# A change to a kernel

A Trainium2 kernel in Tile. Each change is traced through the code before it is run; then its result is given, and at the end why.

## The inputs

From the reference program:

~~~python
D_MODEL = 1024
BATCH = 1
SEQ = 1024
DEPTH = 1
CHUNK = 64
N_META = 16
EPS = 1e-6
POOL_GROUPS = 4
POOL_WINDOWS = (2, 4, 8, 16)
POOL_WIDTH = D_MODEL // 4
POOL_GDIM = POOL_WIDTH // POOL_GROUPS
CONV_WIDTH = D_MODEL // 4
CONV_KSIZE = 31
FOX_HEADS = 8
FOX_HEAD_DIM = 64
FOX_WIDTH = FOX_HEADS * FOX_HEAD_DIM
Q_BLOCK = 128
N_BRANCH = 3
IN_SPLITS = (POOL_WIDTH, CONV_WIDTH, CONV_WIDTH, FOX_WIDTH, FOX_WIDTH, FOX_WIDTH, FOX_HEADS, N_BRANCH * D_MODEL)
N_IN = sum(IN_SPLITS)
N_GROUPS = 4
EXPERTS_PER_GROUP = 4
N_EXPERTS = N_GROUPS * EXPERTS_PER_GROUP
TOP_K = 2
EXPERT_HIDDEN = D_MODEL // 4
MAX_STREAM_OFFSET = 4096
D_RNN = D_MODEL
LRU_BLOCK_W = 256
LRU_BLOCKS = D_RNN // LRU_BLOCK_W
CONV_W = 4
LRU_C = 8.0
MLA_HEADS = 16
V_HEAD = D_MODEL // MLA_HEADS
QK_NOPE = 64
QK_ROPE = 32
QK_HEAD = QK_NOPE + QK_ROPE
Q_LORA = 768
KV_LORA = 256
ROPE_THETA = 10000.0
N_BRANCH_2 = 2
IN_SPLITS_2 = (D_RNN, D_RNN, Q_LORA, KV_LORA, QK_ROPE, N_BRANCH_2 * D_MODEL)
def setup_inputs(seed=0):
    out = dict(first_inputs(seed))
    for name, value in second_inputs(seed + 1).items():
        if name != "x":
            out[name + "_2"] = value
    return out
def setup_inputs(seed=0):
    import zlib
    import numpy as np
    out = dict(_drawn_inputs(seed))
    spreads = {}
    factors = {'router_g_b': 3.791,
     'router_e_b': 6.258,
     'lru_ba_2': 54.642,
     'lru_bx_2': 33.655,
     'q_a_g_2': 4.033,
     'kv_a_g_2': 3.708,
     'q_norm_g_2': 4.871,
     'k_norm_g_2': 4.809,
     'router_group_b_2': 17.303,
     'router_expert_b_2': 13.926}
    for name, (base, spread) in spreads.items():
        noise = np.random.default_rng([zlib.crc32(name.encode()), seed]).standard_normal(out[name].shape)
        drawn = base * np.exp(spread * noise) if base else spread * noise
        out[name] = __import__('jax').numpy.asarray(drawn.astype(out[name].dtype))
    for name, factor in factors.items():
        out[name] = (out[name] * factor).astype(out[name].dtype)
    return out
~~~

## The kernel

This version passes the check below. Parts that the changes do not touch are left out, as marked.

~~~python
from contextlib import ExitStack
import numpy as np
import concourse.bass as bass
import concourse.tile as tile
from concourse import mybir
from concourse._compat import with_exitstack
F32 = mybir.dt.float32
F32R = mybir.dt.float32r
BF = mybir.dt.bfloat16
I32 = mybir.dt.int32
AF = mybir.ActivationFunctionType
OP = mybir.AluOpType
# ... lines 13 to 15 left out
T = 1024
D = 1024
NM = 16
# ... lines 19 to 32 left out
class Side:
# ... lines 34 to 36 left out
    def add(self, tag, gen, after=-1):
        self.q.append((tag, gen, after))
    def step(self):
        tag, gen, _ = self.q[0]
        try:
            v = next(gen)
# ... lines 43 to 61 left out
class Lay:
    def __init__(self, NP, caps, order, small):
# ... lines 64 to 67 left out
        self.MS = self.most()
# ... lines 69 to 71 left out
    def most(self):
        best = 0
        for last in range(self.NP - 1, self.E):
            low = self.caps[last] + 1 if last >= self.NP else 0
            f = {0: 0}
            for p in range(last + 1):
                c, g = self.caps[p], {}
                least = low if p >= self.NP else 0
                for blocks in range(0, 9):
                    rows = max(least, c + 1 + 128 * (blocks - 1)) if blocks else least
                    if rows > T or (blocks == 0 and rows > c):
                        continue
                    for b, n in f.items():
                        k = b + blocks
                        if n + rows <= 2 * T and n + rows < g.get(k, 1 << 30):
                            g[k] = n + rows
# ... lines 88 to 90 left out
class Kern:
    def __init__(self, ctx, tc, A, out, dbg=None):
        self.ctx, self.tc, self.A, self.out, self.dbg_out = ctx, tc, A, out, dbg or {}
# ... lines 94 to 97 left out
        self.slab = ent(tc.tile_pool(name="slab", bufs=1))
# ... lines 99 to 107 left out
        return self.slab.tile([128, SLOT], dt, name="s4", tag="s4", bufs=42)
    def h(self, dt=F32):
        return self.slab.tile([128, 512], dt, name="s2", tag="s2", bufs=8)
# ... lines 111 to 116 left out
        return self.slab.tile([128, n], dt, name=f"{tag}{n}", tag=f"{tag}{n}", bufs=bufs)
# ... lines 118 to 161 left out
        ve, gp, A = self.ve, self.gp, self.A
# ... lines 163 to 214 left out
    def rstd_a(self, ss, n, width, rows=128):
        v, q = self.s(width)[:rows], self.s(width)[:rows]
# ... lines 217 to 228 left out
    def rstd(self, ss, n, width, rows=128):
        return self.rstd_b(*self.rstd_a(ss, n, width, rows))
# ... lines 231 to 266 left out
    def attn_max(self, H, half):
        qA, kA, KM, off = H["qA"], H["kA"], H["KM"], H["sh"]
        b1, b2 = (off + 384, off + 896) if off else (512, 1024)
        mx = self.MX[half][H["n"] % 2]
        for ii in range(4):
            i = 4 * half + ii
            end = off + 128 * (i + 1)
            ch = [(0, min(b1, end), 0)]
            if end > b1:
                ch.append((b1, min(b2, end), min(b1, end - 256)))
            if end > b2:
                ch.append((b2, end, end - 256))
# ... lines 279 to 307 left out
    def attn_stream(self, units, side, lag=2):
        pend, later = [], []
        def pv(it):
            H, U, half, j, rows, c, pf, first, last = it
# ... lines 312 to 314 left out
            self.mm(o[:66, c:], H["v"](j)[:rows], pf[:rows, c:], first, last and not c)
# ... lines 316 to 323 left out
        for u, (tag, geth, half) in enumerate(units):
            side.unit = u
            side.ensure(tag)
            H = geth()
# ... lines 328 to 330 left out
            U = {}
            for n, j in enumerate(order):
                diag = j >= 4 * half
                start = 128 * j - sh - q0
                rows = min(128, q0 + 512 + sh - 128 * j)
# ... lines 336 to 339 left out
                ksl = slice(128 * j, 128 * j + rows)
                qsl = slice(q0 + c, q0 + 512)
                for i, (k, q, K) in enumerate(H["P"]):
                    self.mm(s[:rows, c:], k[:K, ksl], q[:K, qsl], i == 0,
                            i == len(H["P"]) - 1 and not (diag and H["mT"] is not None))
                if diag and H["mT"] is not None:
                    e = min(start + 128, 512)
                    self.mm(s[:rows, c:e], self.idb[:rows, :rows], H["mT"][:rows, 128 + c - start:128 + e - start],
# ... lines 348 to 350 left out
                self.ac.activation(pf[:rows, c:], s[:rows, c:], AF.Exp)
                if diag and H["mT"] is None:
                    self.ac.activation(pf[64:128, start:start + 64], self.zb[64:128, 0:1].to_broadcast([64, 64]), AF.Copy)
                pend.append((H, U, half, j, rows, c, pf, n == 0, n == len(order) - 1))
# ... lines 355 to 368 left out
    def pair_stream(self, units, side, lag):
        pend, later, blk = [], [], 0
        def pv(it):
            Hs, U, half, j, rows, c, pf, first, last = it
# ... lines 373 to 375 left out
            for hh, H in enumerate(Hs):
                self.te.matmul(o[64 * hh:64 * hh + 64, c:], H["v"](j)[:rows], pf[:rows, hh, c:],
# ... lines 378 to 386 left out
        for u, (tag, geth, half) in enumerate(units):
# ... lines 388 to 390 left out
            H = Hs[0]
# ... lines 392 to 395 left out
            for n, j in enumerate(order):
                diag = j >= 4 * half
                start = 128 * j - sh - q0
                rows = min(128, q0 + 512 + sh - 128 * j)
                c = max(0, start)
                ext = 256 - (512 - c) if 64 < 512 - c < 256 else 0
                ksl = slice(128 * j, 128 * j + rows)
                qsl = slice(q0 + c - ext, q0 + 512)
                pf = self.t()[:, :1024].rearrange("p (h q) -> p h q", h=2)
                for hh, H in enumerate(Hs):
                    s = self.p()
                    for i, (k, q, K) in enumerate(H["P"]):
                        self.mm(s[:rows, c - ext:], k[:K, ksl], q[:K, qsl], i == 0,
                                i == len(H["P"]) - 1 and not (diag and H["mT"] is not None))
                    if diag and H["mT"] is not None:
                        e, z = min(start + 128, 512), c - ext
                        self.mm(s[:rows, z:e], self.idb[:rows, :rows], H["mT"][:rows, 128 + z - start:128 + e - start],
                                False, True)
                    self.ac.activation(pf[:rows, hh, c:], s[:rows, c:], AF.Exp)
# ... lines 415 to 422 left out
                elif n == 1:
                    U["acc"] = acc = self.t()[:, :1024].rearrange("p (h q) -> p h q", h=2)
                    eng.tensor_copy(acc[:, :, :c], prev[:, :, :c])
                    eng.tensor_tensor(acc[:rows, :, c:], prev[:rows, :, c:], pf[:rows, :, c:], op=OP.add)
                    prev = None
                else:
                    eng.tensor_tensor(acc[:rows, :, c:], acc[:rows, :, c:], pf[:rows, :, c:], op=OP.add)
                pend.append((Hs, U, half, j, rows, c, pf, n == 0, n == len(order) - 1))
# ... lines 431 to 465 left out
        A = self.A
# ... lines 467 to 501 left out
    def u_one(self):
        A, te, ac, ve = self.A, self.te, self.ac, self.ve
# ... lines 504 to 556 left out
        def rest():
            ss = self.s(4)
            for i in range(4):
                self.sumsq(xs[4 + i][:, :D], ss[:, i:i + 1])
                if i % 2:
                    yield
            r = self.rstd(ss, D, 4)
            for i in range(4):
                ve.tensor_scalar(xs[4 + i][:, :D], xs[4 + i][:, :D], r[:, i:i + 1], None, op0=OP.mult)
                if i % 2:
                    yield
            ps = self.p()
            for k in range(8):
                te.transpose(ps[:, k * NM:(k + 1) * NM], mt[:NM, k * 128:(k + 1) * 128], self.idn[:NM, :NM])
            for k in range(8):
                pk = ps[:, k * NM:(k + 1) * NM]
                ac.activation(self.uh[k][:, 0:NM], pk, AF.Copy, scale=g[:, k:k + 1])
                ve.scalar_tensor_tensor(self.ul[k][:, 0:NM], pk, g[:, k:k + 1], self.uh[k][:, 0:NM],
                                        op0=OP.mult, op1=OP.subtract)
            yield
            for k in range(8):
                ps = self.p()
                for i in range(4):
                    te.transpose(ps[:, i * 128:(i + 1) * 128], xs[4 + i][:, k * 128:(k + 1) * 128], self.idn)
                evac(k, ps, 1)
                if k % 4 == 3:
                    yield
        z = rest()
        for _ in v:
            next(z, None)
    def v_one(self):
        A, ve, ac = self.A, self.ve, self.ac
# ... lines 589 to 595 left out
        for grp, bs in ((0, (1, 2, 3)), (1, (1, 2, 3)), (0, (0,)), (1, (0,)), (0, (4, 5, 6, 7, 8)), (1, (4, 5, 6, 7, 8))):
            nc_, a = (264, 8) if grp == 0 else (256, 0)
            for b in bs:
                rows = 128 if b < 8 else NM
                cs = slice(b * 128, b * 128 + rows)
                p0 = self.p()
                for k in range(8):
# ... lines 603 to 605 left out
                    for u, w in ((uh, wh), (uh, wl), (ul, wh)):
                        f, e = k == 0 and u is uh and w is wh, k == 7 and u is ul
                        self.mm(p0[:rows, :nc_], u, w[:, o:o + nc_], f, e)
                o = (b % 2) * 528 + grp * 264
                hv = V[b // 2][:rows, o:o + 264].rearrange("p (h c) -> p h c", h=4)
                pv = p0[:rows, a:a + 256].rearrange("p (h c) -> p h c", h=4)
                ac.activation(hv[:, :, 0:64], pv, AF.Copy)
                self.gp.tensor_copy(hv[:, :, 64:66], self.one16[:rows, 0:4, :])
                if grp == 0:
                    ve.tensor_add(fg[:rows, b, :], p0[:rows, 0:8], bf[:rows, :])
# ... lines 616 to 619 left out
    def forget(self):
# ... lines 621 to 635 left out
        for b in range(9):
            rows = 128 if b < 8 else NM
            ps = self.p()
            self.te.transpose(ps[:8, :rows], lfv[:rows, b, :], self.idn[:rows, :rows])
            c0 = b * 128
            ac.activation(fr[:8, c0:c0 + rows], ps[:8, :rows], AF.Copy, scale=-1.0)
        F = self.t()
        on = self.t()
# ... lines 644 to 683 left out
        for _ in range(2):
# ... lines 685 to 703 left out
    def prep_one(self, KQ, SE, h, half, Hs):
# ... lines 705 to 707 left out
        if half == 0:
            qA, qB, kA, kB = SE[h % 2]
            H = Hs[h] = dict(n=h, qA=qA, qS=qB, kA=kA, kS=kB, KM=66, KF=67, sh=NM, ad=AD1, mQ=self.mQ1, mT=self.mT1,
# ... lines 711 to 716 left out
        H = Hs[h]
# ... lines 718 to 731 left out
    def make_ys(self):
        self.ys = {}
        z = self.t()
        self.ve.memset(z, 0.0)
        for lay in self.lays:
            ys = self.ys[lay.E] = self.d([lay.RB + lay.MS * 128, D], F32, f"ys{lay.E}")
            for b in range(lay.MS):
                if b % 3 == 0:
                    yield
                self.sy.dma_start(ys[lay.RB + b * 128:lay.RB + (b + 1) * 128, :], z[:, :D])
    def attn_one(self):
# ... lines 743 to 761 left out
        for pr in range(4):
            if pr == 2:
                self.LD, self.LS = 1, 1
                SE[0] = self.sets(64, 67)
                for half in range(2):
                    for _ in prep(0, half):
                        pass
# ... lines 769 to 783 left out
    def attn_units(self, heads, prep, Hs, done):
# ... lines 785 to 791 left out
        for n, h in enumerate(heads):
            def geth(h=h, end=n == len(heads) - 1):
                H = Hs[h]
# ... lines 795 to 809 left out
    def pair_units(self, pairs, prep, Hs, done):
# ... lines 811 to 816 left out
        def ready(n, hs):
            late = []
            def go(x):
# ... lines 820 to 824 left out
                late.append([PUT, *x[1:]])
                return max(v, 0)
            for half in range(2):
                for g, tag in [(prep(h, half), None) for h in hs] + [
                        (mx(h, half), (n, half) if h % 2 else None) for h in hs]:
                    for v in g:
                        if v < 0:
                            late.append([PUT, g, tag])
                            break
                        yield v
                        for x in late:
                            x[0] -= 1
                        if late and late[0][0] <= 0:
                            v = go(late.pop(0))
                            if v:
                                yield v
            while late:
                yield -1
                go(late.pop(0))
# ... lines 844 to 859 left out
        A, ac, ve = self.A, self.ac, self.ve
# ... lines 861 to 893 left out
        A, ac, ve, cw = self.A, self.ac, self.ve, self.cw
# ... lines 895 to 943 left out
        A, ac, ve = self.A, self.ac, self.ve
# ... lines 945 to 982 left out
    def merge_one(self):
# ... lines 984 to 991 left out
        def branch(W, o, ys, nk, g, first, m):
            pa, pb = self.ytile(W, o, ys, nk)
# ... lines 994 to 1017 left out
        for _ in zero:
            pass
# ... lines 1020 to 1033 left out
    def ytile(self, W, o, ys, nk):
        wh, wl = W
        pa, pb = self.p(), self.p()
        for k in range(nk):
            ks = slice(o + k * 128, o + k * 128 + 128)
            for w, j in ((wh, 0), (wh, 1), (wl, 0)):
                f, e = k == 0 and w is wh and j == 0, k == nk - 1 and w is wl
                self.mm(pa, w[:, ks], ys[k][j][:, 0:512], f, e)
                self.mm(pb, w[:, ks], ys[k][j][:, 512:1024], f, e)
# ... lines 1043 to 1065 left out
    def mix_out(self, resid, g_ffn, lay, tag, kept=None):
        ac, ve, te = self.ac, self.ve, self.te
        E = lay.E
# ... lines 1069 to 1072 left out
        vs = self.d([T, D], F32, "vs" + tag)
# ... lines 1074 to 1079 left out
        def router(todo):
            vs = []
            for i, h, r in todo:
# ... lines 1083 to 1089 left out
                vs.append(vT)
            yield
            ps = self.p()
            n = len(vs) * 128
            for j, vT in enumerate(vs):
# ... lines 1095 to 1097 left out
            vs = vT = None
# ... lines 1099 to 1143 left out
        rest = []
        def evac(i, p0, p1):
# ... lines 1146 to 1172 left out
            self.gp.dma_start(vs[rs, :], v[:, :D])
# ... lines 1174 to 1178 left out
        for i in range(G, 8):
# ... lines 1180 to 1184 left out
            for k in range(8):
# ... lines 1186 to 1190 left out
                if i == 7 and k == 3:
                    ch = self.choose(L, lay, 4, 7, R_)
# ... lines 1193 to 1204 left out
            if i == 4:
                R_ = self.route_new(lay)
# ... lines 1207 to 1210 left out
            if i == 5:
                ch = self.choose(L, lay, 0, 4, R_)
# ... lines 1213 to 1219 left out
        for _ in todo:
            pass
        c7 = self.choose(L, lay, 7, 8, R_)
        next(ev)
        next(c7)
        self.LS, self.LD = 0, 6 * lay.NP - 1
# ... lines 1226 to 1231 left out
        return vs, self.route(L, lay, R_, tag)
    def choose(self, L, lay, t0, t1, R):
        ac, ve, te = self.ac, self.ve, self.te
        W = 192
        E, n = lay.E, t1 - t0
        EG = E // 4
        arena, at = self.t(), [0]
# ... lines 1239 to 1272 left out
            ve.tensor_tensor(R["A"][:, k, ts, :].rearrange("p t (g j) -> p t g j", g=4),
                             ohg[:, :, :, None].to_broadcast([128, n, 4, EG]),
                             ohs[k][:, :, None, :].to_broadcast([128, n, 4, EG]), op=OP.mult)
# ... lines 1276 to 1284 left out
        bt = self.slab.tile([128, 2 * SLOT], BF, name="s4", tag="s4", bufs=42)
# ... lines 1286 to 1294 left out
            ve.tensor_tensor(C2[:, k, :, 1, :], R["A"][:, k, ts, :], bc(self.tid[:, ts], E), op=OP.mult)
# ... lines 1296 to 1302 left out
    def route_new(self, lay):
        E, sm, ve, gp = lay.E, self.slab, self.ve, self.gp
# ... lines 1305 to 1325 left out
        for src, dst in ((self.io[:, :E], R["kb"]), (pm, R["kc"])):
            gp.tensor_scalar(dst, src, float(-lay.NP), -131072.0, op0=OP.add, op1=OP.mult)
# ... lines 1328 to 1330 left out
        while p < E:
            q = p
            while q < E and lay.caps[q] == lay.caps[p]:
                q += 1
            gp.memset(R["cap"][:, p:q], float(lay.caps[p]))
            gp.tensor_scalar(R["base"][:, p:q], self.io[:, p:q], float(-p), float(lay.caps[p]),
                             op0=OP.add, op1=OP.mult)
            gp.tensor_scalar(R["base"][:, p:q], R["base"][:, p:q], float(lay.base[p]), None, op0=OP.add)
            p = q
        return R
    def route(self, L, lay, R, tag):
        ve, te = self.ve, self.te
        E, W, sm = lay.E, 192, self.slab
# ... lines 1344 to 1367 left out
        r = dict(lay=lay, idx=idx)
        R["ix"] = None
        r["gen"] = self.route_rest(L, lay, R, tag, r, tr, ar, bt)
        return r
    def route_rest(self, L, lay, R, tag, r, tr, ar, bt):
        ac, ve, te, gp = self.ac, self.ve, self.te, self.gp
        E, MS, RB = lay.E, lay.MS, lay.RB
# ... lines 1375 to 1394 left out
        for _ in range(4):
# ... lines 1396 to 1402 left out
        for _ in range(4):
# ... lines 1404 to 1408 left out
        at = self.t()
# ... lines 1410 to 1433 left out
        slot = sm.tile([128, 16], I32, name="slot", tag="slot", bufs=1)
        ve.tensor_copy(slot, sl)
        nr = sm.tile([128, 1], I32, name="nr", tag="nr", bufs=1)
        ve.tensor_copy(nr, tab[:, 3, E - 1:E])
        yield
        ve.tensor_scalar(sl, sl, float(-RB), None, op0=OP.add)
        floor(sl, 128, lb)
        ve.scalar_tensor_tensor(sl, lb, -128.0, sl, op0=OP.mult, op1=OP.add)
        yield
        C1 = self.t()[:, :16 * MS].rearrange("p (a b) -> p a b", b=MS)
        C2 = self.t(BF)[:, :32 * MS].rearrange("p (a c b) -> p a c b", c=2, b=MS)
        ve.tensor_tensor(C1, self.io[:, None, :MS].to_broadcast([128, 16, MS]),
                         lb[:, :, None].to_broadcast([128, 16, MS]), op=OP.is_equal)
        ac.activation(C2[:, :, 0, :], C1, AF.Copy, scale=self.pcol[:, 0:1])
        ve.tensor_tensor(C2[:, :, 1, :], C1, self.tid[:, :, None].to_broadcast([128, 16, MS]), op=OP.mult)
        C1 = None
        yield
        R1 = self.slab.tile([128, 2 * SLOT], BF, name="s4", tag="s4", bufs=42)[:, :2048]
        R1 = R1.rearrange("p (a b) -> p a b", b=128)
        for h in range(2):
            ve.tensor_tensor(R1[:, 8 * h:8 * h + 8], self.io[:, None, :128].to_broadcast([128, 8, 128]),
                             sl[:, h * 8:h * 8 + 8, None].to_broadcast([128, 8, 128]), op=OP.is_equal)
            yield
        for _ in range(4):
            yield
        ps = self.p()
        for a in range(16):
            te.matmul(ps[:, :2 * MS], R1[:, a, :], C2[:, a].rearrange("p c b -> p (c b)"), start=a == 0, stop=a == 15)
        C2 = R1 = None
        ixf = mk(MS)
        ve.tensor_copy(ixf, ps[:, :MS])
        ve.scalar_tensor_tensor(ixf, ps[:, MS:2 * MS], 128.0, ixf, op0=OP.mult, op1=OP.add)
        lix = sm.tile([128, MS], I32, name="lix", tag="lix", bufs=1)
        ve.tensor_copy(lix, ixf)
        ps = None
        yield
        cw = sm.tile([128, 16], F32, name="cw", tag="cw", bufs=1)
        dg = mk(32).rearrange("p (t g) -> p t g", g=4)
        ve.tensor_tensor(dg, L[:, :, 0:4], R["gm"][:, :, None].to_broadcast([128, 8, 4]), op=OP.subtract)
        ac.activation(dg, dg, AF.Exp)
        pg, d, q = (mk(8) for j in range(3))
        ve.tensor_reduce(pg, dg, axis=AX.X, op=OP.add)
        ve.reciprocal(pg, pg)
        ve.tensor_sub(d, R["m2"], R["m1"])
        ac.activation(d, d, AF.Exp)
        ve.tensor_scalar(q, d, 1.0, None, op0=OP.add)
        ve.reciprocal(q, q)
        ve.tensor_mul(cw[:, 0:8], pg, q)
        ve.tensor_mul(cw[:, 8:16], cw[:, 0:8], d)
        yield
        cmp = self.t()[:, :MS * E].rearrange("p (a b) -> p a b", b=E)
        ve.tensor_tensor(cmp, tab[:, 3, None, :].to_broadcast([128, MS, E]),
                         self.io[:, :MS, None].to_broadcast([128, MS, E]), op=OP.is_le)
        ei, p4 = mk(MS), mk(1)
        ve.tensor_reduce(ei, cmp, axis=AX.X, op=OP.add)
        ve.tensor_scalar(ei, ei, float(E - 1), None, op0=OP.min)
        yield
        wf = mk(6 * MS).rearrange("p (m c) -> p m c", c=6)
        ve.tensor_scalar(p4, self.pcol, 4.0, None, op0=OP.mult)
        for kk in range(6):
            ve.tensor_scalar(wf[:, :, kk], ei, 512.0 if kk < 4 else 256.0, float(kk) if kk < 4 else 128.0 * (kk - 4),
                             op0=OP.mult, op1=OP.add)
        ve.tensor_scalar(wf[:, :, 0:4], wf[:, :, 0:4], p4, None, op0=OP.add)
        ve.tensor_scalar(wf[:, :, 4:6], wf[:, :, 4:6], self.pcol, None, op0=OP.add)
        wi = sm.tile([128, MS, 6], I32, name="wi" + tag, tag="wi" + tag, bufs=1)
        ve.tensor_copy(wi, wf)
        r.update(slot=slot, nr=nr, lix=lix, cw=cw, wi=wi)
    def plan_moe(self, w1, w3, w2, lay, box):
        a1 = w1.rearrange("e (p kk k) h -> e kk p (k h)", kk=4, k=2)
        a3 = w3.rearrange("e (p kk k) h -> e kk p (k h)", kk=4, k=2)
        a2 = w2.rearrange("e (k p) d -> e k p d", k=2)
        lo, hi, al = (lambda t: t[:, 0:512]), (lambda t: t[:, 512:1024]), (lambda t: t[:, 0:1024])
        val = {}
        def src(a, p, k):
            if p < lay.NP:
                return a[p, k]
            def go(dst):
                if p not in val:
                    val.clear()
                    val[p] = self.nc.values_load(
                        box["r"]["idx"][0:1, 2, p:p + 1], engines=[mybir.EngineType.SP], min_val=0, max_val=lay.E - 1)
                self.sy.dma_start(dst, a[bass.ds(val[p], 1), k].rearrange("o p f -> (o p) f"))
            return go
        for p in lay.order:
            for kk in range(4):
# ... lines 1519 to 1525 stand in the diff
        ys = self.ys[lay.E]
        X, Hn, HT, XG, WK = {}, {}, {}, {}, {}
        def gather(b):
            XG[b] = []
            for j, (s, n) in enumerate(lay.units(b)):
                x = self.t()
                gp.indirect_dma_start(out=x[:n, :D], out_offset=None, in_=vs,
                                      in_offset=bass.IndirectOffsetOnAxis(ap=r["idx"][:n, j, b:b + 1], axis=0))
                XG[b].append((x[:n], self.idn[:n, :n], s, n))
        def xT(b):
            X[b] = []
            for x, idn, s, n in XG.pop(b):
                if n <= small:
                    xx = self.t(F32R)[:, :16 * n].rearrange("p (k j n) -> p k j n", k=8, j=2)
                    ps = self.p()
                    for k in range(8):
                        te.transpose(ps[:, k * n:(k + 1) * n], x[:, k * 128:(k + 1) * 128], idn)
                    pv = ps[:, :8 * n].rearrange("p (k n) -> p k n", k=8)
                    ac.activation(xx[:, :, 0, :], pv, AF.Copy)
                    ve.tensor_sub(xx[:, :, 1, :], pv, xx[:, :, 0, :])
                    X[b].append((xx, None, s, n))
                    continue
                xh, xl = self.t(F32R), self.t(F32R)
                m = 512 // n
                for q in range(0, 8, m):
                    ps, w = self.p(), min(m, 8 - q) * n
                    for k in range(q, min(q + m, 8)):
                        te.transpose(ps[:, (k - q) * n:(k - q + 1) * n], x[:, k * 128:(k + 1) * 128], idn)
                    sl = slice(q * n, q * n + w)
                    ac.activation(xh[:, sl], ps[:, :w], AF.Copy)
                    ve.tensor_sub(xl[:, sl], ps[:, :w], xh[:, sl])
                X[b].append((xh, xl, s, n))
        def up(b):
            U = X.pop(b)
            P = [self.p() for _ in U]
            for kk in range(4):
                wh, wl = self.w()
                next(gen, None)
                for k in range(2):
                    for ps, (xh, xl, s, n) in zip(P, U):
                        c = 2 * kk + k
                        if xl is None:
                            ops = [(xh[:, c].rearrange("p j n -> p (j n)"), w) for w in (wh, wl)]
                        else:
                            ops = [(x[:, c * n:(c + 1) * n], w) for x, w in ((xh, wh), (xh, wl), (xl, wh))]
                        m = 2 * n if xl is None else n
                        for j, (x, w) in enumerate(ops):
                            rhs = w[:, :1024].rearrange("p (w k h) -> p w k h", w=2, k=2)[:, :, k, :]
                            te.matmul(ps[:m].rearrange("p (w h) -> p w h", w=2), x, rhs,
                                      start=c == 0 and j == 0, stop=c == 7 and j == len(ops) - 1)
            Hn[b] = []
            for ps, (_, xl, s, n) in zip(P, U):
                h = self.h()
                if xl is None:
                    ac.activation(h[:n], ps[n:2 * n], AF.Copy)
                    ve.tensor_add(h[:n], ps[:n], h[:n])
                    ac.activation(h[:n, 0:256], h[:n, 0:256], AF.Silu)
                    ve.tensor_mul(h[:n, 256:512], h[:n, 0:256], h[:n, 256:512])
                else:
                    ac.activation(h[:n, 0:256], ps[:n, 0:256], AF.Silu)
                    ve.tensor_mul(h[:n, 256:512], h[:n, 0:256], ps[:n, 256:512])
                Hn[b].append((h, s, n))
        def hT(b):
            HT[b] = []
            for h, s, n in Hn.pop(b):
                ps = self.p()
                for k in range(2):
                    te.transpose(ps[:, k * n:(k + 1) * n], h[:n, 256 + k * 128:256 + (k + 1) * 128], self.idn[:n, :n])
                t = self.h(F32R)
                tv = t.rearrange("p (k j n) -> p k j n", k=2, j=2)[:, :, :, :n]
                if n <= small:
                    tv = t[:, :4 * n].rearrange("p (k j n) -> p k j n", k=2, j=2)
                pv = ps[:, 0:2 * n].rearrange("p (k n) -> p k n", k=2)
                ac.activation(tv[:, :, 0, :], pv, AF.Copy)
                ve.tensor_sub(tv[:, :, 1, :], pv, tv[:, :, 0, :])
                t = tv
                HT[b].append((t, s, n))
        def down(b):
            W = WK.pop(b)
            for t, s, n in HT.pop(b):
                p0, p1 = self.p(), self.p()
                for k in range(2):
                    wh, wl = W[k]
                    if n <= small:
                        m, ops = 2 * n, [(t[:, k].rearrange("p j n -> p (j n)"), w) for w in (wh, wl)]
                    else:
                        hh, hl = t[:, k, 0, :], t[:, k, 1, :]
                        m, ops = n, ((hh, wh), (hh, wl), (hl, wh))
                    for j, (a, w) in enumerate(ops):
                        f, e = k == 0 and j == 0, k == 1 and j == len(ops) - 1
                        self.mm(p0[:m], a, w[:, 0:512], f, e)
                        self.mm(p1[:m], a, w[:, 512:1024], f, e)
                y = self.t()
                for ps, o in ((p0, 0), (p1, 512)):
                    if n <= small:
                        ac.activation(y[:n, o:o + 512], ps[n:2 * n], AF.Copy)
                        ve.tensor_add(y[:n, o:o + 512], ps[:n], y[:n, o:o + 512])
                    else:
                        ac.activation(y[:n, o:o + 512], ps[:n], AF.Copy)
                gp.dma_start(ys[s:s + n, :], y[:n, :D])
        O = lay.order
        gen = r.pop("gen")
        gather(O[0])
        gather(O[1])
        self.LS = MLP
        self.w_ahead()
        self.LS, self.LD = MLS, MLD[lay.E]
        xT(O[0])
        for i, b in enumerate(O):
            if i + 2 < len(O):
                gather(O[i + 2])
            if i + 1 < len(O):
                xT(O[i + 1])
# ... lines 1639 to 1648 stand in the diff
                down(O[i - 1])
        hT(O[-1])
        down(O[-1])
        return ys
    def moe_rest(self, r, vs, ys, w1, w3, w2):
        ac, ve, te, gp = self.ac, self.ve, self.te, self.gp
        lay = r["lay"]
        g1 = w1.rearrange("e (p kk k) h -> (e p kk) (k h)", kk=4, k=2)
        g3 = w3.rearrange("e (p kk k) h -> (e p kk) (k h)", kk=4, k=2)
        g2 = w2.rearrange("e r d -> (e r) d")
        def gather(dst, src, ix):
            gp.indirect_dma_start(out=dst, out_offset=None, in_=src,
                                  in_offset=bass.IndirectOffsetOnAxis(ap=ix, axis=0))
        n = r["n"]
        with self.tc.For_i(0, n, 1) as i:
            ix, wx = self.s(1, I32, tag="lx", bufs=1), self.s(6, I32, tag="lw", bufs=1)
            ve.tensor_copy(ix, r["lix"][:, bass.ds(i, 1)])
            ve.tensor_copy(wx, r["wi"][:, bass.ds(i, 1), :].rearrange("p o c -> p (o c)"))
            x = self.t()
            gather(x[:, :D], vs, ix[:, 0:1])
            xh, xl = self.t(F32R), self.t(F32R)
            for q in range(2):
                ps = self.p()
                for k in range(4):
                    kk = 4 * q + k
                    te.transpose(ps[:, k * 128:(k + 1) * 128], x[:, kk * 128:(kk + 1) * 128], self.idn)
                self.split(ps, xh[:, q * 512:q * 512 + 512], xl[:, q * 512:q * 512 + 512])
            ps = self.p()
            for kk in range(4):
                st, wh, wl = self.t(), self.t(F32R), self.t(F32R)
                gather(st[:, 0:512], g1, wx[:, kk:kk + 1])
                gather(st[:, 512:1024], g3, wx[:, kk:kk + 1])
                self.split(st[:, :D], wh[:, :D], wl[:, :D])
                for k in range(2):
                    ks = slice((2 * kk + k) * 128, (2 * kk + k) * 128 + 128)
                    for a, w in ((xh, wh), (xh, wl), (xl, wh)):
                        te.matmul(ps.rearrange("p (w h) -> p w h", w=2), a[:, ks],
                                  w[:, :1024].rearrange("p (w k h) -> p w k h", w=2, k=2)[:, :, k, :],
                                  start=kk == 0 and k == 0 and a is xh and w is wh,
                                  stop=kk == 3 and k == 1 and a is xl)
            h = self.h()
            ac.activation(h[:, 0:256], ps[:, 0:256], AF.Silu)
            ve.tensor_mul(h[:, 256:512], h[:, 0:256], ps[:, 256:512])
            ps = self.p()
            for k in range(2):
                te.transpose(ps[:, k * 128:(k + 1) * 128], h[:, 256 + k * 128:256 + (k + 1) * 128], self.idn)
            t = self.h(F32R)
            self.split(ps[:, 0:256], t[:, 0:256], t[:, 256:512])
            p0, p1 = self.p(), self.p()
            for k in range(2):
                st, wh, wl = self.t(), self.t(F32R), self.t(F32R)
                gather(st[:, :D], g2, wx[:, 4 + k:5 + k])
                self.split(st[:, :D], wh[:, :D], wl[:, :D])
                hh, hl = t[:, k * 128:k * 128 + 128], t[:, 256 + k * 128:256 + k * 128 + 128]
                for a, w in ((hh, wh), (hh, wl), (hl, wh)):
                    f, e = k == 0 and a is hh and w is wh, k == 1 and a is hl
                    self.mm(p0, a, w[:, 0:512], f, e)
                    self.mm(p1, a, w[:, 512:1024], f, e)
            y = self.t()
            ac.activation(y[:, 0:512], p0, AF.Copy)
            ve.tensor_copy(y[:, 512:1024], p1)
            self.sy.dma_start(ys[bass.ds(i * 128 + lay.RB, 128), :], y[:, :D])
    def fetch(self, i, r, ys):
        t = []
        for k in range(2):
            y = self.t()
            self.gp.indirect_dma_start(out=y[:, :D], out_offset=None, in_=ys,
                                       in_offset=bass.IndirectOffsetOnAxis(
                                           ap=r["slot"][:, 8 * k + i:8 * k + i + 1], axis=0))
            t.append(y)
        return t
    def combine(self, i, r, t):
        h = self.hk[i]
        for k in range(2):
            self.ve.scalar_tensor_tensor(h[:, :D], t[k][:, :D], r["cw"][:, 8 * k + i:8 * k + i + 1], h[:, :D],
                                         op0=OP.mult, op1=OP.add)
        return h
    def plan_two(self):
        A = self.A
        wk = A["w_in_2"][0].rearrange("(k p) c -> p k c", p=128)
# ... lines 1729 to 1763 left out
    def join(self, r, ys):
        A, ve, ac, te = self.A, self.ve, self.ac, self.te
# ... lines 1766 to 1768 left out
        for i in range(AH):
            F[i] = self.fetch(i, r, ys)
# ... lines 1771 to 1782 left out
        late = []
        def flush():
            while late:
                sumsq(*late.pop(0))
        def first():
            for i in range(8):
# ... lines 1789 to 1795 left out
                late.append((h[:, :D], ss[:, c:c + 1]))
# ... lines 1797 to 1800 left out
                late.append((y0[:, :D], ss[:, 2 + c:3 + c]))
                X[i] = y0
                h = y0 = y1 = None
                if i + AH < 8:
                    F[i + AH] = self.fetch(i + AH, r, ys)
# ... lines 1806 to 1877 left out
        for _ in range(6):
# ... lines 1879 to 1913 left out
        A, ac, ve = self.A, self.ac, self.ve
# ... lines 1915 to 2039 left out
        A, ac, ve, lt = self.A, self.ac, self.ve, self.lt
# ... lines 2041 to 2087 left out
        A, ac, ve = self.A, self.ac, self.ve
# ... lines 2089 to 2196 left out
    def q_kv(self):
# ... lines 2198 to 2202 left out
        pend, at = [], []
# ... lines 2204 to 2311 left out
        for ip, _ in enumerate(query(0)):
# ... lines 2313 to 2316 left out
        for _ in stage1(0, self.w(), S, early):
            pass
        b = stage2(0, S)
        for _ in query(1):
# ... lines 2321 to 2354 left out
        def rest(h0=h0, k=stage2(3, prev)):
            yield from h0
            yield from k
        a = b = h0 = None
        self.kv_last = rest()
# ... lines 2360 to 2367 left out
    def prep_two(self, RW, SE, h, half, Hs):
        ac, ve = self.ac, self.ve
        pr, hh = divmod(h, 2)
        if half == 0:
            qA, qB, kA, kB = SE[h % 4]
            H = Hs[h] = dict(n=h, qA=qA, qB=qB, kA=kA, kB=kB, KM=96, KF=97, sh=0, ad=AD2, mQ=None, mT=None,
                             P=((kA, qA, 97), (kA, qB, 96), (kB, qA, 96)))
            def v(j, o=66 * h):
                return self.v2[j][:, o:o + 64]
            H["v"] = v
        H = Hs[h]
        sl = slice(half * 512, half * 512 + 512)
        raw = RW[(pr, half)]
        for src, a, b in ((raw[0], "kA", "kB"), (raw[1], "qA", "qB")):
            ps = self.p()
            for i in range(4):
                o = i * 192 + hh * 96
                self.te.transpose(ps[:96, i * 128:(i + 1) * 128], src[:, o:o + 96], self.idn)
            if a == "kA":
                ve.tensor_copy(H[a][:96, sl], ps[:96])
                ve.tensor_sub(H[b][:96, sl], ps[:96], H[a][:96, sl])
            else:
                ac.activation(H[a][:96, sl], ps[:96], AF.Copy, scale=self.qcol[:96])
                ve.scalar_tensor_tensor(H[b][:96, sl], ps[:96], self.qcol[:96], H[a][:96, sl],
                                        op0=OP.mult, op1=OP.subtract)
            yield 550
        raw = None
        if hh:
            del RW[(pr, half)]
            if pr < 7:
                self.raw_two(RW, pr + 1, half)
    def attn_two(self):
        ve, gp = self.ve, self.gp
        self.ms = self.d([8, 128, T], F32, "ms")
        Y, (Hs, RW, SE), RL = {}, self.a2, self.RL2
        self.a2 = self.RL2 = None
        def done(half, pv, acc, c):
            if half == 0:
                Y[c] = (self.t(), [])
            y, accs = Y[c]
            self.ac.activation(y[:, half * 512:half * 512 + 512], pv, AF.Copy)
            accs.append(acc)
            if not half:
                if c == 7:
                    self.mix_ahead(range(6))
                return ()
            Y.pop(c)
            ya, g1 = self.t(), self.t()
            self.sy.dma_start(ya[:, :T], self.yas[c])
            self.sy.dma_start(g1[:, :T], self.g1s[c])
            def fin():
                self.attn_norm(y, RL[c % 2][1], y)
                if c == 0:
                    self.dbg("yb2", y[:, :T])
                ve.tensor_tensor(y[:, :T], y[:, :T], g1[:, :T], op=OP.mult)
                gp.tensor_tensor(y[:, :T], y[:, :T], ya[:, :T], op=OP.add)
                gp.dma_start(self.ms[c], y[:, :T])
            return self.attn_tail(accs, RL[c % 2], fin)
        self.pair_units(8, lambda h, half: self.prep_two(RW, SE, h, half, Hs), Hs, done)
        self.v2 = None
    def run(self):
        A = self.A
        l1, l2 = self.lays = (
            Lay(2, [192] * 9 + [128] * 7, [0, 1, 9, 2, 10, 3, 4, 11, 5, 12, 6, 13, 7, 14, 8, 15], 64),
            Lay(3, [128] * 3 + [192] + [128] * 3 + [96] * 4 + [80] * 6 + [64] * 10 + [48] * 5, list(range(32)), 0))
        b1, b2 = {}, {}
        self.plan_one()
        self.plan_moe(A["exp_w1"][0], A["exp_w3"][0], A["exp_w2"][0], l1, b1)
        self.plan_two()
        self.plan_moe(A["w_gate_2"][0], A["w_up_2"][0], A["w_down_2"][0], l2, b2)
        self.consts()
        self.u_one()
        self.dbg("uT0", self.uh[0].bitcast(F32)[:, NM:NM + T])
        self.attn_one()
        self.LD, self.LS = 3, 1
        self.dbg("yc0", self.ycs[0])
        self.conv_pool_in()
        self.mix_load(A["router_g"][0], A["router_e"][0], A["router_g_b"][0], A["router_e_b"][0],
                      A["norm2_g"][0], 16)
        self.merge_one()
        self.uh = self.ul = None
        vs, b1["r"] = self.mix_out(A["x"][0], A["norm2_g"][0], l1, "1")
        def gains():
            self.fg = (self.bcast(A["final_g"], D, self.t()), self.col(A["norm_mix_g_2"][0], 8))
        ys = self.moe(b1["r"], vs, gains)
        self.moe_rest(b1["r"], vs, ys, A["exp_w1"][0], A["exp_w3"][0], A["exp_w2"][0])
        self.LS, self.LD = 1, 3
        self.join(b1["r"], ys)
        self.lru()
        self.LD, self.LS = 2, 2
        self.latents()
        self.LD, self.LS = 5, 3
        self.mix_load(A["router_group_w_2"][0], A["router_expert_w_2"][0], A["router_group_b_2"][0],
                      A["router_expert_b_2"][0], A["norm_ffn_g_2"][0], 32)
        self.q_kv()
        self.attn_two()
        kept = self.d([T, D], F32, "kept")
        vs, b2["r"] = self.mix_out(self.x2, A["norm_ffn_g_2"][0], l2, "2", kept)
        def rows():
# ... lines 2467 to 2474 stand in the diff
            self.sy.dma_start(self.out[0][i * 128:(i + 1) * 128, :], h[:, :D])
            if i + 6 < 8:
                F[i + 6] = self.fetch(i + 6, b2["r"], ys)
@with_exitstack
def tile_two_blocks(ctx, tc, args, out, dbg=None):
    Kern(ctx, tc, args, out, dbg).run()
_INS = ["x", "meta", "norm1_g", "w_in", "b_forget", "pool_w", "pool_b", "pool_scale", "conv_w", "conv_b",
        "conv_ln_g", "conv_ln_b", "w_out_a", "w_out_b", "w_out_c", "w_o", "norm2_g", "router_g", "router_g_b",
        "router_e", "router_e_b", "exp_w1", "exp_w3", "exp_w2", "final_g", "positions_2", "norm_mix_g_2", "w_in_2",
        "conv_w_2", "conv_b_2", "lru_wa_2", "lru_ba_2", "lru_wx_2", "lru_bx_2", "lru_lambda_2", "q_a_g_2", "w_uq_2",
        "kv_a_g_2", "w_ukv_2", "q_norm_g_2", "k_norm_g_2", "w_out_2", "norm_ffn_g_2", "router_group_w_2",
        "router_group_b_2", "router_expert_w_2", "router_expert_b_2", "w_gate_2", "w_up_2", "w_down_2"]
def kernel(**inputs):
    import concourse.bacc as _bacc
    from concourse.bass_utils import run_bass_kernel_spmd as _run
    nc = _bacc.Bacc("TRN2", target_bir_lowering=False, num_devices=1)
    arrays, args = {}, {}
    for name in _INS:
        a = np.ascontiguousarray(inputs[name])
        arrays[f"in_{name}"] = a
        args[name] = nc.dram_tensor(f"in_{name}", a.shape, mybir.dt.from_np(a.dtype), kind="ExternalInput").ap()
    out = nc.dram_tensor("out_0", (1, T, D), F32, kind="ExternalOutput").ap()
    with tile.TileContext(nc) as tc:
        tile_two_blocks(tc, args, out)
    r = _run(nc, [arrays], core_ids=[0])
    return r.results[0]["out_0"]
~~~

## The check

Each version is built for the chip and then run in the instruction-level simulator with its race detector on. The run must end, and the outputs must be finite and agree with the reference within bounds. A version can fail by a data race, a semaphore race, a deadlock, NaN or inf, wrong values, a read of memory that it has not written, or a refusal by the build. The simulator fills memory that was never written with NaN and refuses most reads of bytes that still belong to an earlier tile. Tile gives a tile its slot at its first write; tiles of one tag take their slots in the order in which the code first writes them, while other ready work may be reordered; a deadlock over slots is found when the kernel is built.

## Change 1, to the kernel above

~~~diff
--- before.py
+++ after.py
@@ -1519,7 +1519,7 @@
                 self.w_add([(lo, src(a1, p, kk)), (hi, src(a3, p, kk))], 1024)
             for k2 in range(2):
                 self.w_add([(al, src(a2, p, k2))], 1024, k2 == 1)
-    def moe(self, r, vs, late=None):
+    def moe(self, r, vs, late, rest=None):
         ac, ve, te, gp = self.ac, self.ve, self.te, self.gp
         lay = r["lay"]
         small = lay.small
@@ -1639,10 +1639,11 @@
             if i:
                 hT(O[i - 1])
             if i == len(O) - 1:
+                r["n"] = self.nc.values_load(r["nr"][0:1, 0:1], min_val=0, max_val=lay.MS)
+                if rest:
+                    rest(r, ys)
                 self.LS, self.LD = 2, 4
-                if late:
-                    late()
-                r["n"] = self.nc.values_load(r["nr"][0:1, 0:1], min_val=0, max_val=lay.MS)
+                late()
             up(b)
             WK[b] = [self.w() for _ in range(2)]
             if i:
@@ -2467,8 +2468,8 @@
             self.hk = [self.t() for _ in range(8)]
             for i, h in enumerate(self.hk):
                 self.sy.dma_start(h[:, :D], kept[i * 128:(i + 1) * 128, :])
-        ys = self.moe(b2["r"], vs, rows)
-        self.moe_rest(b2["r"], vs, ys, A["w_gate_2"][0], A["w_up_2"][0], A["w_down_2"][0])
+        ys = self.moe(b2["r"], vs, rows, lambda r, ys: self.moe_rest(
+            r, vs, ys, A["w_gate_2"][0], A["w_up_2"][0], A["w_down_2"][0]))
         F = {i: self.fetch(i, b2["r"], ys) for i in range(6)}
         for i in range(8):
             h = self.combine(i, b2["r"], F.pop(i))
~~~

### Trace

1. Hunk 1: `moe(self, r, vs, late, rest=None)`; signature only. Hunk 2: at `i == len(O) - 1`, the `values_load` of `r["nr"]` comes first, then `rest(r, ys)`, then `LS, LD = 2, 4`, then `late()`. Hunk 3: layer 2 passes `moe_rest` as a lambda, so its `For_i` (tags s4, s2, lx, lw, PSUM tiles, DRAM `ys`) now stands before the last `up(b)`; the separate call is gone.

2. Names. Layer 1 calls `moe(b1["r"], vs, gains)`, so `rest` is None and its later `moe_rest` call stays; `r["n"]` is still set first. Only the order of `gains` and the load changes. In layer 2 the lambda takes `r, ys` and closes over `vs`, bound by `mix_out`. `ys = self.ys[lay.E]` is set at the top of `moe`. All bound.

3. Do `lix` and `wi` exist at the new place? They are published in one line, `r.update(slot=slot, nr=nr, lix=lix, cw=cw, wi=wi)`, at the end of the generator. The old code read `r["nr"]` in the same iteration, before `up(b)`, which would be a KeyError unless that update had run. Layer 2 has made 31 × 4 = 124 `next(gen, None)` calls by then. All five keys arrive together, so this closes.

4. State at i = 31, at the loop. `hT(30)` is done: HT[30] holds one s2 tile per unit and its PSUM source is read. `xT(31)` ran at i = 30; small is 0, so X[31] is xh and xl for each unit, and cap 48 suggests one unit. WK[30] holds two weight pairs, 4 s4 tiles. `down(29)` is traced, its `ys` store included. No printed PSUM tile is live across the loop.

5. Do the s4 slots suffice, or does the loop wait on tiles freed only after it? `plan_moe` for l2 is the last plan, so at most expert 31's six weights remain. Even all split as pairs they take 12 tiles. Sum: 2 + 4 + 12 = 18 of 42. The loop body in code order holds xh, xl and st, wh, wl of one step, with some overlap; counting every s4 tile of the body without reuse gives 1 + 2 + 12 + 6 + 1 = 22, and 40 is still within 42. The eight `hk` tiles are no longer there, since `late()` follows. Whether other long-lived s4 tiles exist is in left-out lines; real reuse inside the body leaves ample margin. The s2 tag has 8: HT[30] plus h and t of the body.

6. Can weight tiles be loaded before a loop and consumed after it? Their reads by `up(31)` and `down(30)` follow the loop in trace order, and the tiles stay owned until those reads. Layer 1 shows the form: its prefetch for `plan_two` is allowed by LS, LD = 2, 4 before its own `moe_rest`. DMA completion is carried by generated waits; the Trainium skill's DMA page says only the full 16 means landed, and no wait here is written by hand.

7. Register `val[31]` is loaded for SP from `idx` in `go`. If some of expert 31's DMAs are issued after the loop, they use the same loaded value; the straight block before the loop dominates them. `r["n"]` is a separate value. Nothing in the loop alters `val` or `idx`.

8. DRAM `ys`. The loop writes rows `i * 128 + lay.RB` upward, for i below n. `down(30)` and `down(31)` write `ys[s:s + n]`, the fixed units below RB. Does a later unit store overwrite overflow rows? `make_ys` sizes the tensor as RB + MS·128 and zeroes from RB, so the areas are disjoint. `fetch` is traced after `return ys`, hence after loop and `down(31)`.

9. Bytes the loop reads: `vs`, `lix`, `wi`, the identity `self.idn` and the original expert weights through g1, g3, g2. None comes from the last `up` or `down`. Its PSUM `ps`, p0 and p1 are drained in the body, and `start` is set on the first product. Values per block do not depend on where the loop stands.

10. `late()` as `rows` now follows the loop: `hk[i]` loads from `kept`, written in `mix_out`; `combine` reads it after `moe`. Eight tiles beside X[31], WK[30] and the remaining weights repeat the old demand at that place.

11. Riskiest access: X[31], WK[30] and prefetched weights held across the dynamic loop. The bound of 18 tiles under `bufs=42`, with `hk` not yet allocated, closes it as far as printed lines go. The forecast is a pass, with residual doubt over slots held in unseen lines.

Verdict before the run: it passes the check (chance of passing: 82 in 100).

### Result

The version passed the check. It also gave the right result on a Trainium2 chip.

## Why change 1 passed

A near version deadlocked:

~~~text
DeadlockException: Deadlock detected!
Tile s4_9493 (needed by I-9477, BassTileLoopBlock from kernel.py::1666) is waiting for a slot of tag 's4' (without tag= or offset=, a tile's tag is its name) of pool 'slab' (bufs=42); only 26 of that tag's slots are held (by s4_5938, s4_5940, s4_5942, s4_6185, s4_6205, s4_6317, s4_6477, s4_6623, s4_9319, s4_9320, s4_9360, s4_9363, s4_9364, s4_9377, s4_9379, s4_9380, s4_9393, s4_9395, s4_9396, s4_9417, s4_9419, s4_9420, s4_9423, s4_9425, s4_9426, s4_9459), but this control-flow block can't start until as many are free as its body uses.
If the tiles on a line above must be live at the same time, raise bufs= for their tag or give some of them another tag.
[cut]
~~~

From that version to this one:

~~~diff
--- before.py
+++ after.py
@@ -1520,5 +1520,5 @@
             for k2 in range(2):
                 self.w_add([(al, src(a2, p, k2))], 1024, k2 == 1)
-    def moe(self, r, vs, late, rest):
+    def moe(self, r, vs, late, rest=None):
         ac, ve, te, gp = self.ac, self.ve, self.te, self.gp
         lay = r["lay"]
@@ -1640,11 +1640,9 @@
                 hT(O[i - 1])
             if i == len(O) - 1:
+                r["n"] = self.nc.values_load(r["nr"][0:1, 0:1], min_val=0, max_val=lay.MS)
+                if rest:
+                    rest(r, ys)
                 self.LS, self.LD = 2, 4
-                if late:
-                    late()
-                r["n"] = self.nc.values_load(r["nr"][0:1, 0:1], min_val=0, max_val=lay.MS)
-                for _ in gen:
-                    pass
-                rest(r, ys)
+                late()
             up(b)
             WK[b] = [self.w() for _ in range(2)]
@@ -2453,6 +2451,6 @@
         def gains():
             self.fg = (self.bcast(A["final_g"], D, self.t()), self.col(A["norm_mix_g_2"][0], 8))
-        ys = self.moe(b1["r"], vs, gains, lambda r, ys: self.moe_rest(
-            r, vs, ys, A["exp_w1"][0], A["exp_w3"][0], A["exp_w2"][0]))
+        ys = self.moe(b1["r"], vs, gains)
+        self.moe_rest(b1["r"], vs, ys, A["exp_w1"][0], A["exp_w3"][0], A["exp_w2"][0])
         self.LS, self.LD = 1, 3
         self.join(b1["r"], ys)
~~~

The riskiest point is the `s4` tag (`bufs=42`) when the `For_i` of `moe_rest` is placed inside `moe`. The message gives the rule: the block "can't start until as many are free as its body uses". It does not say whether reuse inside the body lowers that number. Tiles whose last readers stand after the loop stay held meanwhile.

In the near version 26 slots were held, so 16 were free and the body needed more. A count of the body's `self.t` calls gives at most 22.

There, layer 1 also ran its loop inside `moe`, and `late()` came before it in both layers. The message names no layer. It is likely layer 1: the eight oldest holders, `s4_5938` to `s4_6623`, have scattered numbers. That fits `hk` tiles kept across the experts, with plan_two prefetch and last-expert tiles behind them.

Here layer 1 calls `self.moe_rest` only after `moe` returns, past the last `up` and `down`. Layer 2 runs `rest(r, ys)` before `late()`, so the eight `hk` tiles of `rows` are not yet taken, and its plan is the last, with no later weights to prefetch. About 2 for X[31], 4 for WK[30] and at most 12 for the last expert make 18, and 18 + 22 = 40 fits 42. Tiles held in left-out code are not in that sum, but the build confirms that it fits.

The trace in hindsight. Step 5 decided it, with step 2 keeping layer 1's loop outside `moe`. The recount agrees: 31 × 4 = 124 calls, a body of 1 + 2 + 12 + 6 + 1 = 22 tiles, 18 held by the estimate, 40 in all. Its phrase "ample margin" leaned on reuse inside the body, which neither the message nor the run shows; the bound itself leaves 2 slots. It also did not state that the whole body's need must be free before the block starts.

Steps 4 and 5 rested on a guess of one unit and on left-out code for long-lived tiles, and step 8 on an unseen `lay.base`. The pass settles slot space at build and values for these inputs; the chip run was right too. How many slots layer 2 really held is not shown.

To carry over. When a Tile dynamic loop is moved amid live tiles, check for each layer that calls it that the slots held by tiles with readers after the loop, plus all those the body uses, fit the tag's `bufs` before the block starts.
